# A change to a kernel

A Trainium2 kernel in Tile. Each change is traced through the code before it is run; then its result is given, and at the end why.

## The inputs

From the reference program:

~~~python
D_MODEL = 1024
BATCH = 1
SEQ = 2048
DEPTH = 2
N_EVEN = (DEPTH + 1) // 2
N_ODD = DEPTH // 2
DN_ALPHA = (2.0 * DEPTH) ** 0.25
DN_BETA = (8.0 * DEPTH) ** -0.25
RNN_WIDTH = D_MODEL // 2
RNN_HEADS = 8
RNN_HEAD_DIM = RNN_WIDTH // RNN_HEADS
CONV_WIDTH = 4
RG_C = 8.0
MLA_HEADS = 8
MLA_NOPE = 64
MLA_ROPE = 32
MLA_V = 64
MLA_Q_RANK = D_MODEL // 4
MLA_KV_RANK = D_MODEL // 8
MLA_WIDTH = MLA_HEADS * MLA_V
ROPE_THETA = 10000.0
Q_BLOCK = 128
AB_WIDTH = RNN_WIDTH + MLA_WIDTH
AB_IN = RNN_WIDTH + AB_WIDTH + MLA_Q_RANK + MLA_KV_RANK + MLA_ROPE
SSD_INNER = 2 * D_MODEL
SSD_HEAD_DIM = 64
SSD_HEADS = SSD_INNER // SSD_HEAD_DIM
SSD_GROUPS = 4
SSD_STATE = 128
SSD_CHUNK = 128
SSD_CONV_DIM = SSD_INNER + 2 * SSD_GROUPS * SSD_STATE
SSD_IN = SSD_INNER + SSD_CONV_DIM + SSD_HEADS
kernel_name = "hybrid_rglru_mla_ssd_deepnorm"
~~~

The reference program's inputs, by name, type and shape:

~~~text
x: float32 [1, 2048, 1024]
positions: int32 [1, 2048]
ab_w_in: float32 [1, 1024, 1952]
ab_conv_w: float32 [1, 4, 512]
ab_conv_b: float32 [1, 512]
ab_gate_a_w: float32 [1, 8, 64, 64]
ab_gate_a_b: float32 [1, 512]
ab_gate_x_w: float32 [1, 8, 64, 64]
ab_gate_x_b: float32 [1, 512]
ab_lambda: float32 [1, 512]
mla_q_norm: float32 [1, 256]
mla_kv_norm: float32 [1, 128]
mla_w_uq: float32 [1, 256, 768]
mla_w_ukv: float32 [1, 128, 1024]
ab_w_out: float32 [1, 1024, 1024]
ab_ln_g: float32 [1, 1024]
ab_ln_b: float32 [1, 1024]
ssd_w_in: float32 [1, 1024, 5152]
ssd_conv_w: float32 [1, 4, 3072]
ssd_conv_b: float32 [1, 3072]
ssd_dt_bias: float32 [1, 32]
ssd_a_log: float32 [1, 32]
ssd_d: float32 [1, 32]
ssd_norm: float32 [1, 2048]
ssd_w_out: float32 [1, 2048, 1024]
ssd_ln_g: float32 [1, 1024]
ssd_ln_b: float32 [1, 1024]
~~~

## The kernel

This version passes the check below. Parts that the changes do not touch are left out, as marked.

~~~python
import math
from contextlib import ExitStack
import concourse.bass as bass
import concourse.tile as tile
from concourse import mybir
F32 = mybir.dt.float32
F32R = mybir.dt.float32r
I32 = mybir.dt.int32
AF = mybir.ActivationFunctionType
ALU = mybir.AluOpType
AX = mybir.AxisListType
P = 128
SEQ = 2048
DM = 1024
CH = 512
NCH = SEQ // CH
KB = DM // P
NT = SEQ // P
# ... lines 19 to 26 left out
GROUPS = [(pr, c, e) for pr in range(4) for c in ((0, 1, 2, 3) if pr % 2 else (3, 2, 1, 0)) for e in range(2)]
EL, TL, LAG, SLACK = 3, 1, 5, 4
GL, GT, RT = 3, 3, 5
DONE, AT, ST, LA = 3, 1, 2, 2
VB = 2
# ... lines 32 to 37 stand in the diff
        self.defer = []
        self.unit = 0
    def later(self, lag, fn):
        self.defer.append((self.unit + lag, fn))
    def tick(self):
        self.unit += 1
        while True:
            due = [d for d in self.defer if d[0] <= self.unit]
            if not due:
                return
            d = due[0]
            self.defer.remove(d)
            d[1]()
    def flush(self):
        while self.defer:
            self.tick()
# ... lines 54 to 60 left out
    def load_at(self, at, slot, src, lag=3, eng=None, rows=None):
        nc, box = self.nc, []
        eng = eng or (nc.vector, nc.gpsimd)
        def read():
            st = self.stp.tile([P, 1024], F32, tag="st", name="st")
            nc.sync.dma_start(out=st, in_=src)
            box.append(st)
        def split():
            dst = self.W[:, slot] if isinstance(slot, int) else slot
            hi, lo = dst[:, 0:1024], dst[:, 1024:2048]
            if rows is not None:
                for k in range(2):
                    h, w = slice(512 * k, 512 * k + 512), rows[:, k:k + 1]
                    nc.scalar.activation(out=hi[:, h], in_=box[0][:, h], func=AF.Copy, scale=w)
                    nc.vector.scalar_tensor_tensor(out=lo[:, h], in0=box[0][:, h], scalar=w, in1=hi[:, h].bitcast(F32),
                                                   op0=ALU.mult, op1=ALU.subtract)
                return
            if eng[0] is nc.vector:
                nc.scalar.copy(hi, box[0])
            else:
                nc.gpsimd.tensor_scalar(out=hi, in0=box[0], scalar1=1.0, scalar2=0.0, op0=ALU.mult, op1=ALU.add)
            for k in range(2):
                h = slice(512 * k, 512 * k + 512)
                self.lo(eng[k], lo[:, h], box[0][:, h], hi[:, h])
        self.later(at + lag, split)
        if at:
            self.later(at, read)
# ... lines 88 to 90 left out
        return self.pp.tile([P, 512], F32, tag="ps", name="ps")
    def lo(self, eng, out, src, hi):
        eng.tensor_tensor(out=out, in0=src, in1=hi.bitcast(F32), op=ALU.subtract)
    def mm3(self, ps, terms):
        n = len(terms)
        for i, ((ah, al), (bh, bl)) in enumerate(terms):
            if i and i % 4 == 0:
                self.tick()
            self.nc.tensor.matmul(ps, ah, bh, start=(i == 0), stop=False)
            self.nc.tensor.matmul(ps, ah, bl, start=False, stop=False)
            self.nc.tensor.matmul(ps, al, bh, start=False, stop=(i == n - 1))
    def load_w(self, slot, src):
        nc = self.nc
        st = self.stp.tile([P, 1024], F32, tag="st", name="st")
        nc.sync.dma_start(out=st, in_=src)
        hi, lo = self.W[:, slot, 0:1024], self.W[:, slot, 1024:2048]
        nc.scalar.copy(hi, st)
        self.lo(nc.gpsimd, lo, st, hi)
    def ktile(self, idx):
        i = idx % self.nring
        t = self.ring[:, i, :] if i < 10 else self.W[:, (i - 10) // 2, (i % 2) * 1024:(i % 2) * 1024 + 1024]
        return t[:, 0:512], t[:, 512:1024]
    def run(self):
        nc, tc, A = self.nc, self.tc, self.A
        with ExitStack() as ctx:
            dp = ctx.enter_context(tc.tile_pool(name="dram", bufs=1, space=bass.MemoryType.DRAM))
            core = ctx.enter_context(tc.tile_pool(name="core", bufs=1))
# ... lines 118 to 121 left out
            self.ring = core.tile([P, 10, 1024], F32R, name="ring")
# ... lines 123 to 128 left out
            D = self.D = {}
            D["y0"] = dp.tile([NT, P, KB, P], F32, name="d_y0")
            D["sg"] = dp.tile([4, P, SEQ], F32, name="d_sg")
            D["kr"] = dp.tile([NCH, P, 2, 512], F32R, name="d_kr")
# ... lines 133 to 139 stand in the diff
            D["y1"] = dp.tile([NT, P, 16, P], F32, name="d_y1")
            self.pp = ctx.enter_context(tc.tile_pool(name="ps", bufs=8, space=bass.MemoryType.PSUM))
            self.layer0()
            with ExitStack() as c2:
                self.l1c = c2.enter_context(tc.tile_pool(name="l1c", bufs=1))
                self.xst = self.l1c.tile([P, 2, 512], F32, name="xst")
# ... lines 146 to 152 left out
    def dump(self):
        for k, ap in self.dbg.items():
            if k in self.D:
                src = self.D[k]
                n = len(src.shape)
                if src.dtype == F32R:
                    src = src.bitcast(F32)
                names = " ".join("abcdefg"[:n])
                fl = src.rearrange(f"{names} -> ({names})").rearrange("(p f) -> p f", p=P)
                self.nc.sync.dma_start(out=ap, in_=fl)
    def xdma(self, c, kp):
# ... lines 164 to 166 left out
            st = self.stp.tile([P, 2, 512], F32, tag="st", name="st")
        self.nc.sync.dma_start(out=st, in_=self.A["xT"][c % NCH, :, 2 * kp:2 * kp + 2, :])
        return st
    def xsplit(self, c, kp, st):
        nc = self.nc
        for j in range(2):
            hi, lo = self.xk(c, 2 * kp + j)
            (nc.vector.tensor_copy if j and kp == 3 else nc.scalar.copy)(hi, st[:, j])
            self.lo(nc.vector if j else nc.gpsimd, lo, st[:, j], hi)
    def xk(self, c, kb):
        return self.ktile(self.xbase + c * KB + kb)
# ... lines 178 to 180 left out
    def layer0(self):
# ... lines 182 to 204 left out
        with ExitStack() as c2:
            self.at = c2.enter_context(tc.tile_pool(name="at", bufs=1))
# ... lines 207 to 209 left out
    def chunk_units(self, c, units, more, done=0):
        nxt = {}
        for u, fn in enumerate(units):
            k = u - (len(units) - 5)
            if more and k >= 0:
                if done <= k < 4:
                    nxt[k] = self.xdma(c + 1, k)
                if done < k < 4:
                    self.xsplit(c + 1, k - 1, nxt[k - 1])
            fn()
            self.tick()
        if more:
            self.xsplit(c + 1, 3, nxt[3])
    def phase_a1(self):
# ... lines 224 to 226 left out
        for st in gst:
            nc.gpsimd.memset(st, 0.0)
        ws = self.stp.tile([P, 1024], F32, tag="st", name="st")
# ... lines 230 to 234 left out
        for kp in range(4):
            if kp < 2:
                hi, lo = (self.W[:, 2, 1024 * i + 512 * kp:1024 * i + 512 * kp + 512] for i in range(2))
                nc.scalar.copy(hi, ws[:, 512 * kp:512 * kp + 512])
                self.lo(v, lo, ws[:, 512 * kp:512 * kp + 512], hi)
# ... lines 240 to 247 left out
        pos = p.tile([P, NT], I32, name="pos")
# ... lines 249 to 252 left out
        self.posf = self.core.tile([P, NT], F32, name="posf")
# ... lines 254 to 277 left out
        def pair(c, q):
# ... lines 279 to 282 left out
            def conv(j, ps):
# ... lines 284 to 294 left out
                def split():
# ... lines 296 to 300 left out
            def gates(j, hl):
                b = 2 * q + j
                for n, (k, vb) in enumerate((("r", V_BA), ("ig", V_BX))):
                    ps = self.psum()
                    self.mm3(ps, [((wab[:, b, n, 0], wab[:, b, n, 1]), (hl[:, 0], hl[:, 1]))])
                    nc.scalar.activation(out=T[k][:, j], in_=ps, func=AF.Sigmoid,
                                         bias=v0[:, vb + b:vb + b + 1])
# ... lines 308 to 361 left out
    def load_wc(self, s, at=1):
# ... lines 363 to 365 left out
            st = self.stp.tile([P, 2, 416], F32, tag="st", name="st")
            nc.sync.dma_start(out=st, in_=self.A["wC"][:, 2 * s:2 * s + 2, :])
            box.append(st)
        def split():
# ... lines 370 to 379 left out
        ps = self.psum()
        self.mm3(ps, [(self.wblk((2, 3, 6, 7)[b], kb), self.xk(c, kb)) for kb in range(KB)])
# ... lines 382 to 399 left out
    def phase_a2(self):
# ... lines 401 to 431 left out
        def ctile(c, t):
            ps = self.psum()
            terms = []
            for kb in range(KB):
                hi, lo = self.xk(c, kb)
                terms.append(((hi[:, t * 128:t * 128 + 128], lo[:, t * 128:t * 128 + 128]), self.wc(kb)))
            self.mm3(ps[:, 0:416], terms)
            def post():
                s = p.tile([P, 4], F32, tag="ss", name="ss", bufs=4)
                cn = p.tile([P, 512], F32, tag="cn", name="cn", bufs=4)
                nc.scalar.activation(out=cn[:, 0:256], in_=ps[:, 0:256], func=AF.Square, accum_out=s[:, 0:1])
                nc.scalar.activation(out=cn[:, 256:384], in_=ps[:, 256:384], func=AF.Square, accum_out=s[:, 1:2])
                nc.gpsimd.tensor_scalar(out=s[:, 2:3], in0=s[:, 0:1], scalar1=1.0 / 256, scalar2=1e-6, op0=ALU.mult, op1=ALU.add)
                nc.gpsimd.tensor_scalar(out=s[:, 3:4], in0=s[:, 1:2], scalar1=1.0 / 128, scalar2=1e-6, op0=ALU.mult, op1=ALU.add)
                nc.gpsimd.tensor_tensor(out=s[:, 0:2], in0=s[:, 2:4], in1=self.half[:, 0:1].to_broadcast([P, 2]), op=ALU.pow)
                def norm():
                    nc.scalar.activation(out=cn[:, 0:256], in_=ps[:, 0:256], func=AF.Copy, scale=s[:, 0:1])
                    nc.scalar.activation(out=cn[:, 256:384], in_=ps[:, 256:384], func=AF.Copy, scale=s[:, 1:2])
                    nc.scalar.copy(cn[:, 384:416], ps[:, 384:416])
                def turn():
                    kk = p.tile([P, 2, 32], F32, tag="kk", name="kk")
                    r, x = self.rope[:, 4 * c + t], cn[:, 384:416]
                    v.tensor_tensor(out=kk[:, 0], in0=x, in1=r[:, 0:32], op=ALU.mult)
                    v.tensor_tensor(out=kk[:, 1, 0:16], in0=x[:, 16:32], in1=r[:, 32:48], op=ALU.mult)
                    v.tensor_tensor(out=kk[:, 1, 16:32], in0=x[:, 0:16], in1=r[:, 48:64], op=ALU.mult)
                    v.tensor_tensor(out=cn[:, 384:512].rearrange("p (a b) -> p a b", a=4),
                                    in0=kk[:, 0:1].to_broadcast([P, 4, 32]), in1=kk[:, 1:2].to_broadcast([P, 4, 32]), op=ALU.add)
                self.later(1, norm)
                self.later(3 if c else 5, turn)
                self.later(5 if c else 8, lambda: post2(cn))
            def post2(cn):
# ... lines 463 to 466 left out
                hi = self.cT[c][:, 0, :, t * 128:t * 128 + 128]
                lo = self.cT[c][:, 1, :, t * 128:t * 128 + 128]
# ... lines 469 to 476 left out
        for c in range(NCH):
            gs = [lambda b=b: gate(b, c) for b in range(4)] if c else []
            cs = [lambda t=t: ctile(c, t) for t in range(4)]
# ... lines 480 to 482 left out
    def load_scaled(self, dst_hi, dst_lo, src, g, lag):
        nc = self.nc
        st = self.stp.tile([P, 1024], F32, tag="st", name="st")
        nc.sync.dma_start(out=st, in_=src)
        def split():
# ... lines 488 to 494 left out
    def qkv_begin(self):
# ... lines 496 to 499 left out
        def vunit(tt):
# ... lines 501 to 505 left out
            def post():
                for b in range(2):
                    hi = vv[:, :, b, tt, 64 * b:64 * b + 64]
                    lo = vv[:, :, b, tt, 64 - 64 * b:128 - 64 * b]
                    nc.scalar.copy(hi, p4[:, :, b])
                    self.lo(v, lo, p4[:, :, b], hi)
            self.later(1, post)
        def kunit(pr, c):
# ... lines 514 to 516 left out
            def post():
                hl = self.stage()
                nc.scalar.copy(hl[:, 0], ps)
                self.lo(v, hl[:, 1], ps, hl[:, 0])
                nc.sync.dma_start(out=self.D["k"][pr, c].bitcast(F32), in_=hl.bitcast(F32))
            self.later(1, post)
        for kb in range(2):
# ... lines 524 to 533 left out
    def phase_qkv(self):
        nc, p = self.nc, self.a3
        cT, D = self.cT, self.D
# ... lines 537 to 544 left out
        def qunit(h, c):
# ... lines 546 to 548 left out
            def post():
                qf = p.tile([P, 512], F32, tag="qf", name="qf", bufs=4)
                r, o = (slice(64, 128), slice(0, 64))[::1 - 2 * (h % 2)]
                nc.vector.tensor_tensor(out=qf[r], in0=ps[r], in1=T[c][r], op=ALU.mult)
                nc.scalar.activation(out=qf[o], in_=ps[o], func=AF.Copy, scale=SCALE)
                nc.sync.dma_start(out=D["q"][h, c], in_=qf)
# ... lines 555 to 582 left out
        self.qst[n] = self.stp.tile([P, 512], F32, tag="st", name="st")
        self.nc.sync.dma_start(out=self.qst[n], in_=self.D["q"][2 * pr + e, c])
    def split_q(self, n):
        nc, st, t = self.nc, self.qst.pop(n), self.ring[:, 8 + n % 2, :]
        nc.gpsimd.tensor_scalar(out=t[:, 0:512], in0=st, scalar1=1.0, scalar2=0.0, op0=ALU.mult, op1=ALU.add)
        self.lo(nc.gpsimd, t[:, 512:1024], st, t[:, 0:512])
    def phase_attn(self):
        nc, A, p, v = self.nc, self.A, self.at, self.nc.vector
        vv = self.W[:, 0:8, :].rearrange("p h (k n) -> p h k n", n=128)
        ring, D = self.ring, self.D
        N = len(GROUPS)
# ... lines 594 to 602 left out
        def scores(n, i):
# ... lines 604 to 627 left out
            def expo(b):
                if n not in prob:
                    while ready and ready[0][0] < n - 1:
                        trans()
                    prob[n] = prp.tile([P, 7424], F32, tag="pr", name="pr")
                ps, nw = banks[b]
                o = 512 * c * i + 64 * i * (i + 1) + 512 * b
                acc = m[:, 6 + b:7 + b] if c else ls[:, i:i + 1]
                nc.scalar.activation(out=prob[n][:, o:o + nw], in_=ps[:, 0:nw], func=AF.Exp, bias=nm, accum_out=acc)
                if b == c:
                    if i == 3:
                        ready.extend((n, kb) for kb in range(4 * c + 4))
                    self.later(1, total)
# ... lines 641 to 669 left out
        def pv():
# ... lines 671 to 681 left out
            if kb == nkb - 1:
                r, o = half(e), half(1 - e)
                def copy():
                    nc.scalar.copy(y[r], acc[o])
                    nc.gpsimd.tensor_tensor(out=g[r], in0=g[r], in1=li[r], op=ALU.mult)
# ... lines 687 to 693 left out
                self.later(1, copy)
                self.later(2, add)
                self.later(3, fin)
        for n in range(N):
            pr, c, e = GROUPS[n]
            su = [b for i in range(4) for b in scores(n, i)]
            for i, s in enumerate(su):
                s()
                self.tick()
                if i == 1 and n + 1 < N:
                    self.split_q(n + 1)
                if i == 2 and n + 2 < N:
# ... lines 706 to 708 left out
            if pr < 3:
                if pr % 2 == 0:
                    self.load_k(pr + 1, c, e)
                elif c == 3:
                    for kc in range(NCH):
                        self.load_k(pr + 1, kc, e)
            k = n - (N - 8)
# ... lines 716 to 718 left out
        while ready or flow or any(d[1].__qualname__.endswith("expo") for d in self.defer):
# ... lines 720 to 722 left out
            if old and k > 3 and not any(x[0] < N - 1 for x in ready + flow):
# ... lines 724 to 727 left out
                st = self.stp.tile([P, 1024], F32, tag="st", name="st")
# ... lines 729 to 734 left out
            else:
                if flow:
                    pv()
                self.tick()
        nc.scalar.copy(self.W[:, 7, 0:1024], st)
        self.lo(v, self.W[:, 7, 1024:2048], st, self.W[:, 7, 0:1024])
        ps = self.out0_ps = [self.psum(), self.psum()]
        for hf in range(2):
            self.out0_mm(ps[hf], 0, hf, 0, 4)
            self.tick()
        for hf in range(2):
            self.out0_mm(ps[hf], 0, hf, 4, 8)
            self.tick()
    def out0_load(self, tt):
        self.nc.sync.dma_start(out=self.ring[:, 6 + tt % 4, :].bitcast(F32),
                               in_=self.D["y0"][tt].rearrange("p k n -> p (k n)"))
    def out0_split(self, tt):
        nc, r = self.nc, 2 * (tt % 3)
        src = self.ring[:, 6 + tt % 4, :].bitcast(F32)
        nc.scalar.copy(self.ring[:, r, :], src)
        for k, eng in enumerate((nc.vector, nc.gpsimd)):
            h = slice(512 * k, 512 * k + 512)
            self.lo(eng, self.ring[:, r + 1, h], src[:, h], self.ring[:, r, h])
    def out0_mm(self, ps, tt, half, k0, k1):
        r, n0 = 2 * (tt % 3), half * 512
        for kb in range(k0, k1):
            ah, al = (self.ring[:, r + s, kb * 128:kb * 128 + 128] for s in range(2))
            bh, bl = self.W[:, kb, n0:n0 + 512], self.W[:, kb, 1024 + n0:1536 + n0]
            self.nc.tensor.matmul(ps, ah, bh, start=(kb == 0), stop=False)
            self.nc.tensor.matmul(ps, ah, bl, start=False, stop=False)
            self.nc.tensor.matmul(ps, al, bh, start=False, stop=(kb == KB - 1))
    def phase_out0(self, p):
        nc, A, D = self.nc, self.A, self.D
# ... lines 768 to 774 left out
        def unit(tt, half):
            if tt == 0:
                ps = self.out0_ps[half]
            else:
                ps = self.psum()
                self.out0_mm(ps, tt, half, 0, 4)
                self.tick()
                self.out0_mm(ps, tt, half, 4, 8)
            def post():
                x, s = xs[tt]
                self.residual(x, s, ps, half)
                if half:
                    self.later(1, lambda: scale(x, s))
            self.later(2, post)
            def scale(x, s):
                self.layernorm(x, s, gb)
                nc.sync.dma_start(out=D["x1"][tt * P:tt * P + P, :], in_=x)
                self.later(4, lambda: turn(x))
            def turn(x):
                c, t = divmod(tt, 4)
                st = []
                for hf in range(2):
                    pt = self.psum()
                    for j in range(4):
                        kb = 4 * hf + j
# ... lines 800 to 802 left out
                    f = self.xst[:, hf].rearrange("p (j n) -> p j n", j=4)
                    nc.scalar.copy(f, p3)
# ... lines 805 to 811 stand in the diff
        for tt in range(NT):
            if tt + 1 < NT:
                load_x(tt + 1)
            if 0 < tt and tt + 1 < NT:
# ... lines 816 to 828 stand in the diff
                self.ssd_weights()
            for half in range(2):
                unit(tt, half)
                self.tick()
    def dt_setup(self, p):
        nc, A = self.nc, self.A
        self.wdt = p.tile([P, KB, 64], F32R, name="wdt", bufs=1)
        st = self.stp.tile([P, KB, 32], F32, tag="st", name="st")
        nc.sync.dma_start(out=st, in_=A["wdt"])
        nc.scalar.copy(self.wdt[:, :, 0:32], st)
        self.lo(nc.vector, self.wdt[:, :, 32:64], st, self.wdt[:, :, 0:32])
        self.dtv = p.tile([P, 2, 32], F32, name="dtv", bufs=1)
        nc.sync.dma_start(out=self.dtv, in_=A["dtv"].partition_broadcast(P))
        nc.scalar.activation(out=self.dtv[:, 1], in_=self.dtv[:, 1], func=AF.Exp)
    def dt_tile(self, p, tt, xt):
        nc = self.nc
        c, t = divmod(tt, 4)
        ps = self.psum()
        for kb in range(KB):
            for s in range(2):
                nc.tensor.matmul(ps[0:64, 0:128], self.wdt[:, kb], xt[kb // 4][:, kb % 4, s], start=(kb == 0 and s == 0),
                                 stop=(kb == KB - 1 and s == 1))
# ... lines 851 to 853 left out
        def post():
            nc.scalar.copy(d, ps[0:64, 0:128])
            self.later(2, turn)
        def turn():
# ... lines 858 to 866 left out
        self.later(1, post)
    def dt_chunk(self, p, c, dr):
        nc, D = self.nc, self.D
# ... lines 870 to 872 left out
        tcol = lambda i: tab[:, :, :, i].rearrange("p g t h -> p t g h")
        flat = lambda a: a.rearrange("p (t g h) -> p t g h", t=4, g=4)
        v = nc.vector
        adt, cs, dd, dt = z[:, 0], z[:, 1], z[:, 2], z[:, 4]
        v.tensor_copy(tcol(0), flat(dt))
        v.scalar_tensor_tensor(out=adt.rearrange("p (t h) -> p t h", h=32),
                               in0=dt.rearrange("p (t h) -> p t h", h=32), scalar=-1.0,
                               in1=self.dtv[:, 1:2].to_broadcast([P, 4, 32]), op0=ALU.mult, op1=ALU.mult)
        def sums():
            ps = self.psum()
# ... lines 883 to 889 stand in the diff
            nc.scalar.activation(out=dd, in_=dd, func=AF.Exp)
            v.tensor_tensor(out=tcol(3), in0=flat(dd), in1=flat(dt), op=ALU.mult)
        def turn():
            pt = self.psum()
            for t in range(4):
                nc.tensor.transpose(pt[0:32, t * 128:t * 128 + 128], cs[:, t * 32:t * 32 + 32], self.ident)
            ct = p.tile([32, 512], F32, tag="dct", name="dct", bufs=1)
            nc.scalar.copy(ct, pt[0:32])
            nc.sync.dma_start(out=D["cs"][4 * c:4 * c + 4].rearrange("t h n -> h t n"),
# ... lines 899 to 902 left out
        self.later(6, turn)
    def wslot(self, s):
        return s if s < 4 else (8, 9, 4, 5, 6, 7)[s - 4]
    def ssd_weights(self):
# ... lines 907 to 927 stand in the diff
        cst = self.cst
        vec = pc.tile([P, 24, 5], F32, name="vec1")
        nc.sync.dma_start(out=vec, in_=A["vec1"])
        halo = pc.tile([P, 6, 3], F32, name="halo1")
# ... lines 932 to 938 stand in the diff
            g, c = divmod(n, NCH)
            t = S[n]["tab"] = p.tile([P, 4, 5, 8], F32, tag="tab", name="tab", bufs=2)
            nc.sync.dma_start(out=t, in_=D["tab"][c, g])
        def conv(g, u, ps, o):
            b = blk(g, 6 + u if u < 4 else u)
            w = lambda k: vec[:, b, k:k + 1]
            nc.scalar.activation(out=o, in_=ps, func=AF.Identity, scale=w(3), bias=w(4))
            def taps():
                for k in range(3):
                    d = 3 - k
                    for dst, src in ((o[:, d:], ps[:, :512 - d]), (o[:, :d], halo[:, u, k:])):
                        v.scalar_tensor_tensor(out=dst, in0=src, scalar=w(k), in1=dst, op0=ALU.mult, op1=ALU.add)
                v.tensor_copy(halo[:, u], ps[:, 509:512])
                self.later(1, lambda: nc.scalar.activation(out=o, in_=o, func=AF.Silu))
# ... lines 953 to 959 stand in the diff
                else:
                    yield self.wblk(self.wslot(s), kb), x
        def post(n, s, ps):
            g, c = divmod(n, NCH)
            st = S[n]
            if s < 4:
                z = st["z", s] = p.tile([P, 512], F32, tag="z", name="z", bufs=6)
                nc.scalar.activation(out=z, in_=ps, func=AF.Silu)
            elif s >= 6:
                o = st["x", s - 6] = pc.tile([P, 512], F32, tag="xT", name="xT", bufs=7)
                conv(g, s - 6, ps, o)
            else:
# ... lines 972 to 990 stand in the diff
        def bc(ap):
            return ap.rearrange("p (h n) -> p h n", h=8)
        hb = lambda a: a.rearrange("p (h o) -> p h o", o=1).to_broadcast([P, 8, 64])
        def step(n, j, t0):
            g, c = divmod(n, NCH)
            tt = 4 * c + j
            first, last = tt == 0, tt == NT - 1
            tok = slice(j * 128, j * 128 + 128)
            R = {}
            def prep():
                if j == 0:
                    table(n)
# ... lines 1003 to 1020 stand in the diff
                for u in range(4):
                    nc.tensor.transpose(px[:, u * 128:u * 128 + 128], st["x", u][:, tok], self.ident)
                pb = R["pb"] = self.psum()
# ... lines 1024 to 1030 stand in the diff
                    t1 = R["t1"] = p.tile([P, 512], F32, tag="t1", name="t1")
                    v.tensor_tensor(out=bc(t1), in0=bc(px), in1=hb(dd), op=ALU.mult)
                bh = R["bh"] = p.tile([P, 2, 128], F32R, tag="bh", name="bh")
                nc.scalar.copy(bh[:, 0], pb[:, 0:128])
                cbm = p.tile([P, 128], F32, tag="cbm", name="cbm")
                v.tensor_tensor(out=cbm, in0=pb[:, 128:256], in1=cst[:, C_TRI:C_TRI + 128], op=ALU.mult)
# ... lines 1037 to 1045 stand in the diff
                    self.lo(nc.gpsimd, ch[:, 1], S[n]["C"][:, tok], ch[:, 0])
                v.tensor_tensor(out=bc(xs), in0=bc(px), in1=hb(dsk[:, 8 * g:8 * g + 8]), op=ALU.mult)
            def split():
                if not last:
                    xd = R["xd"] = p.tile([P, 2, 512], F32R, tag="xd", name="xd")
                    nc.scalar.copy(xd[:, 0], R["t1"])
                    self.lo(v, xd[:, 1], R["t1"], xd[:, 0])
                    if not first:
                        nc.gpsimd.tensor_tensor(out=bc(h), in0=bc(h), in1=hb(R["t"][4]), op=ALU.mult)
            def products():
# ... lines 1056 to 1062 stand in the diff
                    hl = G["hl"]
                    po = R["po"] = self.psum()
                    self.mm3(po, [((ch[:, 0], ch[:, 1]), (hl[:, 0], hl[:, 1]))])
                if not last:
                    pst = R["pst"] = self.psum()
                    self.mm3(pst, [((bh[:, 0], bh[:, 1]), (xd[:, 0], xd[:, 1]))])
            def state():
                if first:
                    v.tensor_copy(h, R["pst"])
                elif not last:
                    v.tensor_tensor(out=h, in0=h, in1=R["pst"], op=ALU.add)
                y = R["y"] = p.tile([P, 512], F32, tag="y", name="y", bufs=2)
                if first:
                    v.tensor_tensor(out=y, in0=R["xs"], in1=R["py"], op=ALU.add)
                else:
                    v.tensor_tensor(out=bc(y), in0=bc(R["po"]), in1=hb(R["t"][2]), op=ALU.mult)
                    v.tensor_tensor(out=y, in0=y, in1=R["py"], op=ALU.add)
                    nc.gpsimd.tensor_tensor(out=y, in0=y, in1=R["xs"], op=ALU.add)
                if not last:
                    hl = G["hl"] = p.tile([P, 2, 512], F32R, tag="hl", name="hl")
                    nc.scalar.copy(hl[:, 0], h)
                    self.lo(v, hl[:, 1], h, hl[:, 0])
                nc.gpsimd.tensor_tensor(out=y, in0=y, in1=S[n]["z", j], op=ALU.mult)
# ... lines 1086 to 1092 stand in the diff
            def scale():
                nc.scalar.activation(out=R["y"], in_=R["y"], func=AF.Copy, scale=R["q"][:, 2:3])
            def back():
                y = R["y"]
                pt = R["pt"] = self.psum()
                for u in range(4):
                    nc.tensor.transpose(pt[:, u * 128:u * 128 + 128], y[:, u * 128:u * 128 + 128], self.ident)
            def store():
# ... lines 1101 to 1107 stand in the diff
            nonlocal p, h, dsk
            self.flush_of("phase_out0", "dt_")
            self.o0.close()
            p = ctx.enter_context(self.tc.tile_pool(name="l1", bufs=1))
            dsk = p.tile([P, 32], F32, name="dsk")
            nc.sync.dma_start(out=dsk, in_=A["dsk"].partition_broadcast(P))
            h = p.tile([P, 512], F32, name="h")
        def unit_order(n):
            if n == 0:
                return [4, 5, 6, 7, 8, 9, 0, 1, 2, 3]
# ... lines 1118 to 1124 stand in the diff
            if n:
                for j in range(4):
                    step(n - 1, j, 5 + 5 * j)
            if c == NCH - 1 and g + 1 < 4:
                for s, at in ((4, 1), (5, 2), (6, 6), (7, 10), (8, 14), (0, 16), (1, 19), (2, 21), (3, 24), (9, 26)):
                    self.load_at(at, self.wslot(s), A["w1"][g + 1, s])
            if n == N - 1:
                self.out1_weights()
            if c == 0:
# ... lines 1134 to 1150 stand in the diff
    def out1_weights(self):
        self.o1w = {}
        self.nw = self.core.tile([P, 16], F32, name="nw")
        self.nc.sync.dma_start(out=self.nw, in_=self.A["nw"])
        for k, (sl, at) in enumerate(((4, 5), (5, 8), (6, 9), (0, 12), (1, 13), (2, 15), (3, 16), (8, 18), (9, 19), (7, 21))):
            self.o1w[k] = self.W[:, sl]
# ... lines 1157 to 1168 stand in the diff
        ps = self.psum()
        if half == VISITS[i][1][0] and i + 1 < len(VISITS):
# ... lines 1171 to 1179 stand in the diff
            self.nc.tensor.matmul(ps, ah, bh, start=(kb == 0), stop=False)
            self.nc.tensor.matmul(ps, ah, bl, start=False, stop=False)
            self.nc.tensor.matmul(ps, al, bh, start=False, stop=(kb == 15))
            if kb % 4 == 3:
                self.tick()
        return ps
    def out1_left(self, i, pool, tag, bufs):
        nc, tt = self.nc, VISITS[i][0]
# ... lines 1188 to 1190 left out
        ps = self.out1_mm(i, 0)
        def post():
            nc.vector.scalar_tensor_tensor(out=x, in0=x, scalar=ALPHA, in1=ps, op0=ALU.mult, op1=ALU.add)
            nc.sync.dma_start(out=rows, in_=x)
        self.later(2, post)
# ... lines 1196 to 1198 left out
    def phase_out1(self):
        nc, A, D = self.nc, self.A, self.D
        with ExitStack() as c1:
# ... lines 1202 to 1213 left out
            def post(tt, half, ps, only):
                x, s = xs[tt]
                if only:
                    self.statistics(x, s, 0)
                self.residual(x, s, ps, half)
                if half:
                    self.later(1, lambda: scale(tt, x, s))
            def scale(tt, x, s):
                if tt < NT - 1:
# ... lines 1223 to 1225 left out
                for h in (slice(512, 1024), slice(0, 512)):
                    self.layernorm(x, s, gb, h, nc.vector if h.start == 0 else nc.gpsimd)
                    nc.sync.dma_start(out=self.out[tt * P:tt * P + P, h], in_=x[:, h])
            for i in range(F1, len(VISITS)):
# ... lines 1230 to 1235 left out
                for half in halves:
                    ps = self.out1_mm(i, half)
                    self.later(2, lambda tt=tt, half=half, ps=ps, only=halves == (1,): post(tt, half, ps, only))
            self.flush()
    def residual(self, x, s, ps, half):
        nc = self.nc
        n0 = half * 512
        xh = x[:, n0:n0 + 512]
# ... lines 1244 to 1252 left out
    def layernorm(self, x, s, gb, h=slice(0, DM), eng=None):
        nc, x = self.nc, x[:, h]
        nc.vector.tensor_scalar(out=x, in0=x, scalar1=s[:, 12:13], scalar2=s[:, 15:16], op0=ALU.subtract, op1=ALU.mult)
# ... lines 1256 to 1259 left out
        for k, eng in enumerate((nc.vector, nc.gpsimd)):
            h = slice(512 * k, 512 * k + 512)
            eng.tensor_tensor(out=x[:, h], in0=x[:, h], in1=gb[:, 1, h], op=ALU.add)
    def softplus(self, z, src):
        nc = self.nc
        t, e, q, o = z[:, 1], z[:, 2], z[:, 3], z[:, 4]
        nc.vector.tensor_scalar(out=t, in0=src, scalar1=-1.0, scalar2=None, op0=ALU.mult)
        nc.vector.tensor_tensor(out=t, in0=t, in1=src, op=ALU.min)
        nc.scalar.activation(out=e, in_=t, func=AF.Exp)
# ... lines 1269 to 1277 left out
        nc.vector.scalar_tensor_tensor(out=o, in0=src, scalar=0.0, in1=t, op0=ALU.max, op1=ALU.add)
# ... lines 1279 to 1292 left out
def arrange(inp):
# ... lines 1294 to 1298 left out
    o["xT"] = c(g["x"][0].T.reshape(KB, P, NCH, CH).transpose(2, 1, 0, 3))
    o["x"] = c(g["x"][0])
    o["pos"] = c(g["positions"][0].reshape(NT, P).T)
    o["wA"] = c(w[:, :1536].reshape(KB, P, 12, P).transpose(2, 1, 0, 3).reshape(12, P, 1024))
# ... lines 1303 to 1349 left out
~~~

## The check

Each version is built for the chip and then run in the instruction-level simulator with its race detector on. The run must end, and the outputs must be finite and agree with the reference within bounds. A version can fail by a data race, a semaphore race, a deadlock, NaN or inf, wrong values, a read of memory that it has not written, or a refusal by the build. The simulator fills memory that was never written with NaN and refuses most reads of bytes that still belong to an earlier tile. Tile gives a tile its slot at its first write; tiles of one tag take their slots in the order in which the code first writes them, while other ready work may be reordered; a deadlock over slots is found when the kernel is built.

## Change 1, to the kernel above

~~~diff
--- before.py
+++ after.py
@@ -32,6 +32,7 @@
 SP, F1, F2 = 4, 6, 3
 VISITS = ([(t, (0,)) for t in range(F1 + F2)] + [(t, (1,)) for t in range(F1 + F2)]
           + [(t, (0, 1)) for t in range(F1 + F2, NT)])
+XS = (2, 3, 6, 7, 8, 9, 4, 5, 0, 1)
 class K:
     def __init__(self, tc, A, out, dbg=None):
         self.tc, self.nc, self.A, self.out, self.dbg = tc, tc.nc, A, out, dbg or {}
@@ -133,7 +134,7 @@
             D["q"] = dp.tile([8, NCH, P, 512], F32, name="d_q")
             D["k"] = dp.tile([4, NCH, P, 2, 512], F32R, name="d_k")
             D["x1"] = dp.tile([SEQ, DM], F32, name="d_x1")
-            D["x1T"] = dp.tile([NCH, P, KB, 512], F32, name="d_x1T")
+            D["x1T"] = dp.tile([NCH, P, KB, 2, 512], F32R, name="d_x1T")
             D["li"] = dp.tile([len(GROUPS), 512], F32, name="d_li")
             D["cs"] = dp.tile([NT, 32, P], F32, name="d_cs")
             D["tab"] = dp.tile([NCH, 4, P, 4, 5, 8], F32, name="d_tab")
@@ -805,7 +806,7 @@
                     nc.scalar.copy(o[:, :, 0], p3)
                     self.lo(nc.gpsimd, o[:, :, 1], f, o[:, :, 0])
                     st.append(o)
-                    nc.sync.dma_start(out=D["x1T"][c, :, 4 * hf:4 * hf + 4, t * 128:t * 128 + 128], in_=f)
+                    nc.sync.dma_start(out=D["x1T"][c, :, 4 * hf:4 * hf + 4, :, t * 128:t * 128 + 128].bitcast(F32), in_=o.bitcast(F32))
                 self.later(2, lambda: self.dt_tile(p, tt, st))
         self.dt_setup(p)
         load_x(0)
@@ -816,13 +817,8 @@
                 self.later(1, lambda tt=tt: self.out0_split(tt + 1))
             if 0 < tt and tt + 3 < NT:
                 self.later(2, lambda tt=tt: self.out0_load(tt + 3))
-            if tt == NT - 2:
-                self.load_xk(0, 0, 1)
-                self.later(3, lambda: (self.split_xk(0, 0, 1), self.load_xk(0, 4, 5)))
             if tt == NT - 1:
-                self.load_xk(0, 2, 3)
-                self.later(1, lambda: (self.split_xk(0, 2, 3), self.load_xk(0, 6, 7)))
-                self.later(2, lambda: self.split_xk(0, 4, 5))
+                self.load_xk(0, *range(KB))
             if tt in (9, 10):
                 self.load_at(0, tt - 1, A["w1"][0, tt - 5])
             if tt == NT - 1:
@@ -883,7 +879,7 @@
             nc.tensor.matmul(ps[:, 0:128], self.cst[:, C_TRI:C_TRI + 128], adt, start=True, stop=True)
             nc.tensor.matmul(ps[:, 128:256], self.cst[:, C_ONE:C_ONE + 128], adt, start=True, stop=True)
             v.tensor_copy(cs, ps[:, 0:128])
-            v.tensor_copy(tcol(1), flat(ps[:, 0:128]))
+            v.tensor_scalar(out=tcol(1), in0=flat(ps[:, 0:128]), scalar1=-1.0, scalar2=None, op0=ALU.mult)
             v.tensor_tensor(out=dd, in0=ps[:, 128:256], in1=cs, op=ALU.subtract)
             nc.scalar.activation(out=tcol(4), in_=flat(ps[:, 128:256]), func=AF.Exp)
             nc.scalar.activation(out=tcol(2), in_=flat(cs), func=AF.Exp)
@@ -907,21 +903,12 @@
         A = self.A
         for s, at in ((6, 1), (7, 1), (8, 4), (9, 5), (0, 7), (1, 8), (2, 10), (3, 11)):
             self.load_at(at, self.wslot(s), A["w1"][0, s])
-    def xslot(self, kb):
-        return self.ring[:, (2 + kb) % 8, :]
-    def xstage(self, n, kb):
-        if n and kb in (4, 5):
-            return self.xst[:, kb - 4]
-        return self.ring[:, 8 + kb // 2 % (3 if n else 2), kb % 2 * 512:kb % 2 * 512 + 512].bitcast(F32)
+    def xslot(self, n, kb):
+        return self.ring[:, XS[(KB * n + kb) % 10], :]
     def load_xk(self, n, *kbs):
         for kb in kbs:
-            self.nc.sync.dma_start(out=self.xstage(n, kb), in_=self.D["x1T"][n % NCH, :, kb])
-    def split_xk(self, n, *kbs):
-        nc = self.nc
-        for kb in kbs:
-            t, st = self.xslot(kb), self.xstage(n, kb)
-            nc.scalar.copy(t[:, 0:512], st)
-            self.lo((nc.vector, nc.gpsimd)[kb == 3], t[:, 512:1024], st, t[:, 0:512])
+            self.nc.sync.dma_start(out=self.xslot(n, kb).bitcast(F32),
+                                   in_=self.D["x1T"][n % NCH, :, kb].bitcast(F32).rearrange("p s n -> p (s n)"))
     def phase_ssd(self, ctx):
         self.nring = 10
         nc, A, pc, D, v = self.nc, self.A, self.l1c, self.D, self.nc.vector
@@ -932,7 +919,7 @@
         p = h = dsk = None
         blk = lambda g, s: (g * 4 + s - 6) if s >= 6 else (16 + g if s == 4 else 20 + g)
         N = 4 * NCH
-        xslot, load_xk, split_xk = self.xslot, self.load_xk, self.split_xk
+        xslot, load_xk = self.xslot, self.load_xk
         zw = lambda kb, s: self.W[:, kb // 2, s * 1024 + (kb % 2) * 512:s * 1024 + (kb % 2) * 512 + 512]
         G, S = {}, {}
         def table(n):
@@ -953,7 +940,7 @@
             self.later(1, taps)
         def terms(n, s):
             for kb in range(KB):
-                t = xslot(kb)
+                t = xslot(n, kb)
                 x = t[:, 0:512], t[:, 512:1024]
                 if s < 4:
                     yield tuple(a[:, s * 128:s * 128 + 128] for a in x), (zw(kb, 0), zw(kb, 1))
@@ -972,19 +959,32 @@
                 nm = "BC"[s - 4]
                 o = st[nm] = pc.tile([P, 512], F32, tag=nm, name=nm, bufs=2)
                 conv(g, s, ps, o)
-        def pair(n, ss, mid=None, end=None):
+        def pair(n, ss, mid=None, free=None):
             us = [(s, self.psum(), list(terms(n, s))) for s in ss]
+            def block(ps, tm, k):
+                (ah, al), (bh, bl) = tm[k]
+                nc.tensor.matmul(ps, ah, bh, start=(k == 0), stop=False)
+                nc.tensor.matmul(ps, ah, bl, start=False, stop=False)
+                nc.tensor.matmul(ps, al, bh, start=False, stop=(k == KB - 1))
+            def done(s, ps):
+                self.later(5 if n == 0 and s < 2 else 2, lambda: post(n, s, ps))
+            if free:
+                for k in range(KB):
+                    for s, ps, tm in us:
+                        block(ps, tm, k)
+                    free(k)
+                    if k == KB - 1:
+                        for s, ps, tm in us:
+                            done(s, ps)
+                    if k % 2:
+                        self.tick()
+                return
             for hf in range(2):
                 for s, ps, tm in us:
                     for k in range(4 * hf, 4 * hf + 4):
-                        (ah, al), (bh, bl) = tm[k]
-                        nc.tensor.matmul(ps, ah, bh, start=(k == 0), stop=False)
-                        nc.tensor.matmul(ps, ah, bl, start=False, stop=False)
-                        nc.tensor.matmul(ps, al, bh, start=False, stop=(k == KB - 1))
-                    if hf and end and s == ss[-1]:
-                        end()
+                        block(ps, tm, k)
                     if hf:
-                        self.later(5 if n == 0 and s < 2 else 2, lambda s=s, ps=ps: post(n, s, ps))
+                        done(s, ps)
                     self.tick()
                 if mid and not hf:
                     mid()
@@ -1003,18 +1003,12 @@
                 R["t"] = [S[n]["tab"][:, j, i] for i in range(5)]
                 e = p.tile([P, 8, 128], F32, tag="e", name="e", bufs=2)
                 nc.sync.dma_start(out=e, in_=D["cs"][tt, 8 * g:8 * g + 8].partition_broadcast(P))
-                R["e"] = [e[:, 0:4], e[:, 4:8]]
-            def decay():
-                dt, cs, ecs, dd, cd = R["t"]
-                for hf in range(2):
-                    e = R["e"][hf]
-                    for k in range(4):
-                        hd = 4 * hf + k
-                        v.tensor_scalar(out=e[:, k], in0=e[:, k], scalar1=cs[:, hd:hd + 1], scalar2=0.0,
-                                        op0=ALU.subtract, op1=ALU.min)
+                R["e"] = e
             def expo():
-                for e in R["e"]:
-                    nc.scalar.activation(out=e, in_=e, func=AF.Exp)
+                dt, ncs, ecs, dd, cd = R["t"]
+                e = R["e"]
+                for hd in range(8):
+                    nc.scalar.activation(out=e[:, hd], in_=e[:, hd], func=AF.Exp, bias=ncs[:, hd:hd + 1])
             def turn():
                 st = S[n]
                 px = R["px"] = self.psum()
@@ -1024,7 +1018,7 @@
                 nc.tensor.transpose(pb[:, 0:128], st["B"][:, tok], self.ident)
                 nc.tensor.matmul(pb[:, 128:256], st["B"][:, tok], st["C"][:, tok], start=True, stop=True)
             def spread():
-                dt, cs, ecs, dd, cd = R["t"]
+                dt, ncs, ecs, dd, cd = R["t"]
                 px, pb = R["px"], R["pb"]
                 xs = R["xs"] = p.tile([P, 512], F32, tag="xs", name="xs")
                 if not last:
@@ -1037,9 +1031,9 @@
                 self.lo(v, bh[:, 1], pb[:, 0:128], bh[:, 0])
                 xf = R["xf"] = p.tile([P, 512], F32, tag="xf", name="xf")
                 v.tensor_tensor(out=bc(xf), in0=bc(px), in1=hb(dt), op=ALU.mult)
-                for e in R["e"]:
-                    v.tensor_tensor(out=e, in0=e, in1=cbm.rearrange("p (o n) -> p o n", o=1).to_broadcast([P, 4, 128]),
-                                    op=ALU.mult)
+                v.scalar_tensor_tensor(out=R["e"], in0=R["e"], scalar=1.0,
+                                       in1=cbm.rearrange("p (o n) -> p o n", o=1).to_broadcast([P, 8, 128]),
+                                       op0=ALU.min, op1=ALU.mult)
                 if not first:
                     ch = R["ch"] = p.tile([P, 2, 128], F32R, tag="ch", name="ch")
                     nc.scalar.copy(ch[:, 0], S[n]["C"][:, tok])
@@ -1056,7 +1050,7 @@
                 bh, ch, xd, xf, hl = (R.get(k) for k in ("bh", "ch", "xd", "xf", "hl"))
                 py = R["py"] = self.psum()
                 for k in range(8):
-                    o, e = slice(k * 64, k * 64 + 64), R["e"][k // 4][:, k % 4]
+                    o, e = slice(k * 64, k * 64 + 64), R["e"][:, k]
                     for r in (slice(0, 64), slice(64, 128)):
                         nc.tensor.matmul(py[r, o], e[:, r], xf[:, o], start=True, stop=True)
                 if not first:
@@ -1086,7 +1080,7 @@
             def norm():
                 y = R["y"]
                 q = R["q"] = p.tile([P, 4], F32, tag="q", name="q", bufs=2)
-                j2 = R["e"][0].rearrange("p k n -> p (k n)")
+                j2 = R["e"][:, 0:4].rearrange("p k n -> p (k n)")
                 nc.scalar.activation(out=j2, in_=y, func=AF.Square, accum_out=q[:, 0:1])
                 nc.gpsimd.tensor_scalar(out=q[:, 1:2], in0=q[:, 0:1], scalar1=1.0 / 512, scalar2=1e-6, op0=ALU.mult, op1=ALU.add)
                 nc.gpsimd.tensor_tensor(out=q[:, 2:3], in0=q[:, 1:2], in1=self.half[:, 0:1], op=ALU.pow)
@@ -1101,7 +1095,7 @@
                 o = p.tile([P, 512], F32, tag="yo", name="yo", bufs=2)
                 nc.scalar.copy(o, R["pt"])
                 nc.sync.dma_start(out=D["y1"][tt, :, 4 * g:4 * g + 4].rearrange("p k n -> p (k n)"), in_=o)
-            for at, fn in ((-4, prep), (-1, decay), (0, expo), (0, turn), (0, spread), (2, split), (4, products), (4, state),
+            for at, fn in ((-4, prep), (-1, expo), (0, turn), (0, spread), (2, split), (4, products), (4, state),
                            (6, norm), (8, scale), (10, back), (10, store)):
                 self.later(t0 + at, fn)
         def open_l1():
@@ -1118,7 +1112,6 @@
             if n == N - 1:
                 return [0, 1, 6, 7, 2, 8, 3, 4, 9, 5]
             return [4, 5, 6, 7, 8, 0, 1, 2, 3, 9] if n % NCH == 0 else [4, 5, 0, 6, 1, 7, 2, 8, 3, 9]
-        split_xk(0, 6, 7)
         for n in range(N):
             g, c = divmod(n, NCH)
             S[n] = {}
@@ -1134,17 +1127,17 @@
                 self.later(4, lambda: v.memset(halo, 0.0))
             order = unit_order(n)
             for i in range(0, 10, 2):
-                more, mid = n + 1 < N, None
+                more, mid, free = n + 1 < N, None, None
                 if i == 4:
                     if more:
-                        load_xk(n + 1, 0, 1, 2, 3, 4, 5)
+                        load_xk(n + 1, 0, 1)
                     else:
                         self.out1_y(0)
                 if more and i == 8:
-                    mid = lambda: (split_xk(n + 1, 0, 1), load_xk(n + 1, 6, 7), split_xk(n + 1, 2, 3), open_l1() if n == 0 else None)
+                    free = lambda k: (load_xk(n + 1, k + 2) if k < 6 else None, open_l1() if n == 0 and k == 4 else None)
                 if not more and i == 8:
                     mid = lambda: (self.out1_split(0), self.out1_y(1))
-                pair(n, order[i:i + 2], mid, (lambda: split_xk(n + 1, 4, 5, 6, 7)) if more and i == 8 else None)
+                pair(n, order[i:i + 2], mid, free)
         for j in range(4):
             step(N - 1, j, 5 + SP * j)
         self.out1_first()
@@ -1157,12 +1150,14 @@
             self.load_at(at, sl, self.A["wo1"][k], rows=self.nw[:, 2 * (k % 8):2 * (k % 8) + 2])
     def out1_y(self, i):
         if i < len(VISITS):
-            self.nc.sync.dma_start(out=self.ring[:, 8:10].bitcast(F32).rearrange("p a n -> p (a n)"),
+            self.nc.sync.dma_start(out=self.ring[:, 0:2].bitcast(F32).rearrange("p a n -> p (a n)"),
                                    in_=self.D["y1"][VISITS[i][0]].rearrange("p k n -> p (k n)"))
+    def out1_slots(self, i, q):
+        return [self.ring[:, XS[4 * (i % 2) + 2 * k + q]] for k in range(2)]
     def out1_split(self, i):
-        nc, r = self.nc, 2 + 4 * (i % 2)
+        nc = self.nc
         for q in range(2):
-            src, hi, lo = self.ring[:, 8 + q].bitcast(F32), self.ring[:, r + q], self.ring[:, (r + 2 + q) % 8]
+            src, (hi, lo) = self.ring[:, q].bitcast(F32), self.out1_slots(i, q)
             nc.scalar.copy(hi, src)
             self.lo(nc.gpsimd if q else nc.vector, lo, src, hi)
     def out1_mm(self, i, half):
@@ -1171,9 +1166,8 @@
             self.out1_split(i + 1)
             self.out1_y(i + 2)
         for kb in range(16):
-            r = 2 + 4 * (i % 2) + kb // 8
             n0 = kb % 8 * 128
-            ah, al = self.ring[:, r, n0:n0 + 128], self.ring[:, (r + 2) % 8, n0:n0 + 128]
+            ah, al = (x[:, n0:n0 + 128] for x in self.out1_slots(i, kb // 8))
             w = self.o1w[half * 8 + kb // 2]
             m0 = kb % 2 * 512
             bh, bl = w[:, m0:m0 + 512], w[:, 1024 + m0:1536 + m0]
~~~

### Trace

1. Hunks in order.
- `XS` maps a running index to one of the 10 `ring` slots.
- `D["x1T"]` becomes F32R [4,128,8,2,512], holding hi and lo.
- The `turn` DMA writes `o` (hi, lo) instead of `f`.
- Staging and splits at tt 14/15 give way to `load_xk(0, *range(KB))` at tt 15.
- `tcol(1)` holds −cs.
- `xslot(n, kb)` rotates; `load_xk` DMAs straight into the slot; `xstage`, `split_xk` removed.
- `terms` uses `xslot(n, kb)`; `pair` gains the `free` path.
- `decay` removed; `expo` is 8 Exp activations with `bias=ncs`, moved to −1.
- `spread` clamps with min 1.0, then multiplies by `cbm`, over [P,8,128].
- `products`, `norm` re-index `R["e"]`.
- Main loop: loads kb 0,1 at i=4, kb 2..7 and `open_l1` through `free`.
- `out1_y` lands in ring 0:2; `out1_slots` picks hi/lo through `XS`.

2. x1T write. `o[:, :, 0]` is copied from `p3` (4×128), and `dt_tile` reads `xt[..][:, kb % 4, s]`, so `o` is [P,4,2,128]. The destination slice is [P,4,2,128]; kb step 1024, s step 512, runs of 128 elements (512 B), 1024 runs per DMA. Both sides are bitcast to F32, so the sync queue does no cast. The read `x1T[c, :, kb]` flattened "(s n)" gives hi in 0:512 and lo in 512:1024, as `terms` slices them. Growth is in DRAM only.

3. Load at tt=15. Chunk 0 was written by `turn` of tt 0..3, long before. Slots for n=0: XS[0..7] = 2,3,6,7,8,9,4,5. Does out0 still need any of them? `out0_split(15)` is deferred from tt=14 by one tick; `unit(14, 0)` ticks, so it is traced before tt=15 starts. It read ring 6+15%4 = 9 and wrote r = 2·(15%3) = 0, slots 0 and 1. `unit(14)` read slots 4,5 and is already traced. The last `out0_load` is for tile 15, deferred from tt=12. `unit(15)` reads slots 0,1, which n=0 avoids. Tile orders the overwrites after the earlier readers from the access history.

4. Rotation. n=1: indices 8..15 → XS[8],XS[9],XS[0..5] = 0,1,2,3,6,7,8,9. At i=4 of n=0, kb 0,1 go to slots 0,1, unused by n=0. In general (8(n+1)+0,1) = 8n+8, 8n+9, the two free indices. `free(k)` loads kb k+2 of n+1 at index 8n+10+k ≡ 8n+k, the slot of (n, k), traced just after both blocks k of the last pair. n=7: index 56+k, and n=8 kb k+2 is 66+k ≡ 56+k. n=14→15 likewise: 112+k against 122+k. k=0..5 covers kb 2..7, so all eight are written before `terms(n+1)` reads.

5. `free` path accumulation. Two PSUM tiles interleave per k; each is its own bank, start at k=0, stop at k=7. Ticks at k=1,3,5,7 make 4, the old count. `done` for both falls after 3 ticks; formerly after 2 and 3. The first post moves one tick later; for n≥1 these are z or x units read from t0=5 onward, with lag 2. `open_l1` at k=4 follows 2 ticks, as `mid` did; its `flush_of` body is left out.

6. out1 slots. n=15 uses indices 120..127 → slots 2,3,6,7,8,9,4,5, leaving 0,1 free for `out1_y(0)` at i=4. `out1_split(0)` at `mid` writes q=0: XS[0],XS[2] = 2,6; q=1: XS[1],XS[3] = 3,7. Those hold kb 0..3, whose matmuls (hf=0) are traced before `mid`. Odd visits use 8,4 and 9,5. `out1_mm` reads the same mapping by `kb // 8`. No live slot is hit.

7. Table column 1. The `ncs` column is read in `expo` only; `ecs`, `dd` and `D["cs"]` come from `cs`, unchanged. `tensor_scalar` with one PSUM input and an SBUF output is legal. The bias `ncs[:, hd:hd+1]` is an fp32 per-partition pointer from `tab`, loaded by `prep` at −4. `scalar_tensor_tensor` has two SBUF inputs both starting at partition 0.

8. The exponent. Old code: `op0=ALU.subtract, op1=ALU.min` with 0.0, so Exp saw min(cs_n − cs_p, 0). New code: Exp sees cs_n − cs_p unclamped. `adt = −dt·exp(a_log)` is negative and `cs` is its triangular running sum over 128 tokens, so cs falls with the token. For free index n before partition p, the masked half, cs_n − cs_p is positive, at most the whole decay over the 128 tokens. fp32 exp overflows above about 88.7 (ln 3.4e38). That needs a mean dt·A above 88.7/127 ≈ 0.70 per token for one of 32 heads in one of 16 tiles. The drawn `dtv` values are not printed. With the usual initialisation of such a layer (A up to 16, softplus of the dt bias up to 0.1), a head has dt·A near 1 or more, and dt = softplus(bias + projection) rises further with the projection's spread. Then the sum passes 88.7 and `e` after `expo` holds a value past fp32 range.

9. What follows the overflow? The Trainium skill, "ScalarE: Activation LUTs", states that Exp of +Inf gives +Inf and that out-of-range inputs are handled by clamping; it does not give the value for a finite input near 100. In exact fp32 it is inf. `spread` then computes min(inf, 1.0) = 1.0, times `cbm`, which is zero on the masked half through `C_TRI`, giving 0. So the inf would not reach `py`. On the kept half exp ≤ 1 up to rounding and the clamp agrees with the old result. The inf does exist, however, in the output of the `expo` activation, written to SBUF and read by the next VectorE instruction; that is an inf on the way.

10. Removed waits. `decay` ordered the `e` DMA before Exp; the activation now depends on the DMA directly and on `tab`. Tag "e" keeps bufs=2 with lifetime −4 to +6, unchanged.

11. Weighing. Slot rotation, layout, PSUM groups and out1 mapping all close on printed lines. The one open fault is step 8: an unclamped Exp that overflows on every schedule once a head's decay over a tile passes 88.7, which depends on unprinted input values but is likely. The clamp `op0=ALU.min` cleans the final output, so a pass remains possible if the inputs are mild or only outputs are judged. The forecast is an inf at the first `expo` of a strongly decaying head.

Verdict before the run: it produces NaN or inf (chance of passing: 42 in 100).

### Result

The version produced NaN or inf.

~~~text
NonfiniteError: dt.float32@e_11650_set+768:[[1024, 128], [1, 128]]_acted has 506 nonfinite elements, 3.08837890625%
~~~

## Trying a fix

Step 8 found it. The message's `e` at offset 768 with row step 1024 is `e[:, 6]`, head 6 of the [P, 8, 128] tile; 506 of its 128·128 exponentials overflowed. The clamp must precede Exp, so `min(e, -ncs)` goes into `expo`, keeping the bias form.

~~~diff
--- before.py
+++ after.py
@@ -1008,4 +1008,6 @@
                 dt, ncs, ecs, dd, cd = R["t"]
                 e = R["e"]
+                v.scalar_tensor_tensor(out=e, in0=ncs.rearrange("p (h o) -> p h o", o=1).to_broadcast([P, 8, 128]),
+                                       scalar=-1.0, in1=e, op0=ALU.mult, op1=ALU.min)
                 for hd in range(8):
                     nc.scalar.activation(out=e[:, hd], in_=e[:, hd], func=AF.Exp, bias=ncs[:, hd:hd + 1])
~~~

Each Exp now sees min(cs_n, cs_p) − cs_p, which is at most 0, so its result is at most 1 up to the table's error, and the kept half is unchanged. The new instruction uses forms printed elsewhere: a broadcast `in0` and an in-place output. It needs no new tile or slot. The remaining risk is a second fault in the slot rotation, the `free` path or the out1 mapping, none of which shows one on the printed lines. Chance of passing: 86 in 100.

The patched version passed the check.

The run confirms that clamping before Exp removes the inf; the patched version was not run on a chip. The patch cures the fault and keeps the bias form. It gives up part of the removal of `decay`: the eight Exp activations again wait for a VectorE instruction over all of `e`. The `op0=ALU.min` with 1.0 in `spread` could now go. No run tested the slot rotation, the `free` path or `out1_slots` alone.

## Why change 1 failed

The deciding rule comes from the message: a non-finite activation result stops the run, before the `op0=ALU.min` in `spread` is reached. Before the change, `decay` protected these lines with `op0=ALU.subtract, op1=ALU.min` and 0.0, so Exp never saw a positive argument.

By the code, the failing version's min with 1.0 turns the overflowed value into 1 before `cbm` multiplies it, so likely only the checker objects; no chip run is shown.

The trace in hindsight. Step 8 decided it, and its deciding claim holds.

Step 8 rested on a guess about unprinted `dtv` values; the message settles it for one head. It also settles step 11's doubt: an intermediate inf fails even though a clamp follows. Step 2 inferred the shape of `o`, step 5 left `flush_of` unseen, and step 9 assumed the contents of `C_TRI`, all from left-out lines. The patched version keeps the slot rotation, the `free` path and the `out1_slots` mapping and passes, so the run shows no fault in what steps 2 to 6 trace, though it tests none of these hunks alone. The trace named no second fault, and none showed.

To carry over. When a change moves a clamp from before an Exp to after it, bound the unclamped argument over the whole tile, masked half included, against the fp32 overflow near 88.7; the simulator rejects a non-finite activation result even when the next instruction would remove it.
